# A change to a kernel

A Trainium2 kernel in Tile for eight cores. Each change is traced through the code before it is run; then its result is given, and at the end why.

## The inputs

From the reference program:

~~~python
D_MODEL = 1024
BATCH = 1
SEQ = 1024
DEPTH = 1
D_MIX = D_MODEL
NSA_HEADS = 8
NSA_KV_HEADS = 2
NSA_HEAD_DIM = 64
NSA_WIDTH = NSA_HEADS * NSA_HEAD_DIM
NSA_KV_WIDTH = NSA_KV_HEADS * NSA_HEAD_DIM
CMP_LEN = 32
CMP_STRIDE = 16
CMP_HIDDEN = 2 * NSA_HEAD_DIM
SLC_BLOCK = 64
SLC_TOPN = 16
WINDOW = 512
Q_BLOCK = 128
HG_HEADS = 4
HG_KEY_DIM = 128
HG_VAL_DIM = 128
HG_WIDTH = HG_HEADS * HG_VAL_DIM
HG_CHUNK = 64
ROPE_THETA = 500000.0
ROT_DIM = NSA_HEAD_DIM // 4
D_FF = 4 * D_MODEL
EPS = 1e-6
NEG = -1e30
IN_SPLITS = (NSA_WIDTH, NSA_KV_WIDTH, NSA_KV_WIDTH, NSA_KV_WIDTH, NSA_KV_WIDTH,
             NSA_KV_WIDTH, NSA_KV_WIDTH, NSA_HEADS * 3,
             HG_HEADS * HG_KEY_DIM, HG_HEADS * HG_KEY_DIM, HG_WIDTH, HG_WIDTH)
D_IN = sum(IN_SPLITS)
kernel_name = 'hymba_nsa_hgrn2_block'
_drawn_inputs = setup_float32
def setup_float32(seed: int = 0) -> dict:
    key = jax.random.key(0)
    ks = jax.random.split(key, 18)
    f32 = jnp.float32
    def w(k, shape, fan_in):
        return jax.random.normal(k, shape, f32) * fan_in ** -0.5
    def gain(k, shape):
        return 1.0 + 0.02 * jax.random.normal(k, shape, f32)
    L = DEPTH
    return {
        'x': jax.random.normal(ks[0], (BATCH, SEQ, D_MODEL), f32),
        'attn_norm': gain(ks[1], (L, D_MODEL)),
        'w_in': w(ks[2], (L, D_MODEL, D_IN), D_MODEL),
        'q_norm': gain(ks[3], (L, NSA_HEAD_DIM)),
        'k_norm': gain(ks[4], (L, NSA_HEAD_DIM)),
        'cmp_pe_k': 0.02 * jax.random.normal(ks[5], (L, CMP_LEN, NSA_HEAD_DIM), f32),
        'cmp_w1_k': w(ks[6], (L, CMP_LEN * NSA_HEAD_DIM, CMP_HIDDEN), CMP_LEN * NSA_HEAD_DIM),
        'cmp_w2_k': w(ks[7], (L, CMP_HIDDEN, NSA_HEAD_DIM), CMP_HIDDEN),
        'cmp_pe_v': 0.02 * jax.random.normal(ks[8], (L, CMP_LEN, NSA_HEAD_DIM), f32),
        'cmp_w1_v': w(ks[9], (L, CMP_LEN * NSA_HEAD_DIM, CMP_HIDDEN), CMP_LEN * NSA_HEAD_DIM),
        'cmp_w2_v': w(ks[10], (L, CMP_HIDDEN, NSA_HEAD_DIM), CMP_HIDDEN),
        'nsa_out_norm': gain(ks[11], (L, NSA_WIDTH)),
        'hgrn_lb': 0.5 * jax.random.normal(ks[12], (L + 1, HG_HEADS * HG_KEY_DIM), f32),
        'hgrn_out_norm': gain(ks[13], (L, HG_VAL_DIM)),
        'w_out': w(ks[14], (L, D_MIX, D_MODEL), D_MIX),
        'mlp_norm': gain(ks[15], (L, D_MODEL)),
        'w_mlp_in': w(ks[16], (L, D_MODEL, D_FF), D_MODEL),
        'w_mlp_out': w(ks[17], (L, D_FF, D_MODEL), D_FF),
    }
def setup_float32(seed=0):
    import zlib
    import numpy as np
    out = dict(_drawn_inputs(seed))
    spreads = {}
    factors = {'attn_norm': 3.052,
     'q_norm': 7.249,
     'k_norm': 8.0,
     'cmp_pe_k': 47.903,
     'nsa_out_norm': 36.96,
     'hgrn_out_norm': 7.829,
     'mlp_norm': 11.148,
     'cmp_pe_v': 8.0}
    for name, (base, spread) in spreads.items():
        noise = np.random.default_rng([zlib.crc32(name.encode()), seed]).standard_normal(out[name].shape)
        drawn = base * np.exp(spread * noise) if base else spread * noise
        out[name] = __import__('jax').numpy.asarray(drawn.astype(out[name].dtype))
    for name, factor in factors.items():
        out[name] = (out[name] * factor).astype(out[name].dtype)
    return out
def setup_inputs():
    return {k: jnp.asarray(v).astype(jnp.bfloat16) for k, v in setup_float32(0).items()}
~~~

## The kernel

This version passes the check below. Parts that the changes do not touch are left out, as marked.

~~~python
import numpy as np
import ml_dtypes
import concourse.bass as bass
import concourse.tile as tile
from concourse import mybir
F32 = mybir.dt.float32
F16 = mybir.dt.float16
BF = mybir.dt.bfloat16
U8 = mybir.dt.uint8
ALU = mybir.AluOpType
AF = mybir.ActivationFunctionType
AX = mybir.AxisListType
P = 128
S = 1024
D = 1024
NEG = -1e30
EPS = 1e-6
RG = [list(range(8))]
def input_shard_spec():
    return {}
def _consts():
    i = np.arange(128)
    ident = np.eye(128, dtype=np.float32)
    causal = np.where(i[None, :] > i[:, None], NEG, 0.0)
    causal_t = causal.T.copy()
    far = np.where(i[None, :] <= i[:, None], NEG, 0.0)
    far_t = far.T.copy()
# ... lines 28 to 33 left out
    cb = np.concatenate([ident, causal, causal_t, far, far_t], axis=1).astype(ml_dtypes.bfloat16)
# ... lines 35 to 49 left out
def kernel(tc, ins, outs):
# ... lines 51 to 54 left out
    k.cb_d = nc.inline_tensor(cb_np, name="cb")
# ... lines 56 to 58 left out
    k.pid = pid = nc.partition_id()
    k.wv = ins["w_in"][0].rearrange("(kt p) n -> p kt n", p=P)
    persist = tc.sbuf_pool(name="persist", bufs=1)
    pp = persist.__enter__()
    k.cb = pp.tile([P, 640], BF, name="cbt")
    k.ident = pp.tile([P, P], F16, name="ident16")
    k.y_send = pp.tile([P, 8, 256], F16, name="y_send")
    y_recv = pp.tile([P, 8, 256], F16, name="y_recv")
    k.xown = pp.tile([P, D], BF, name="xown")
    k.wout = pp.tile([P, 8, D], BF, name="wout")
    k.w1 = pp.tile([P, 8, 4096], BF, name="w1")
    k.g_attn = pp.tile([P, 8], BF, name="g_attn")
    k.g_attn32 = pp.tile([P, 8], F32, name="g_attn32")
    k.g_mlp = pp.tile([P, 8], BF, name="g_mlp")
    k.g_no = pp.tile([P, 4], BF, name="g_no")
    k.eps = pp.tile([P, 1], F32, name="epst")
# ... lines 75 to 83 left out
    persist.__exit__(None, None, None)
def _load_rows(k):
    nc, ins = k.nc, k.ins
    nc.sync.dma_start(out=k.xown[:], in_=ins["x"][0, bass.ds(k.pid * P, P), :])
    nc.sync.dma_start(out=k.g_mlp[:], in_=ins["mlp_norm"][0].rearrange("(kt p) -> p kt", p=P))
    nc.sync.dma_start(out=k.g_no[:], in_=ins["nsa_out_norm"][0].rearrange("(kt p) -> p kt", p=P))
    nc.sync.dma_start(out=k.wout[:], in_=ins["w_out"][0].rearrange("(kt p) n -> p kt n", p=P))
    w1v = ins["w_mlp_in"][0].rearrange("(kt p) n -> p kt n", p=P)
    for q in range(3):
        nc.sync.dma_start(out=k.w1[:, :, q * 1024:(q + 1) * 1024], in_=w1v[:, :, q * 1024:(q + 1) * 1024])
def _load_w1_last(k):
    w1v = k.ins["w_mlp_in"][0].rearrange("(kt p) n -> p kt n", p=P)
    k.nc.sync.dma_start(out=k.w1[:, :, 3072:4096], in_=w1v[:, :, 3072:4096])
def _rope(nc, eng, zg, r1, r2, ct, st):
    a, n = zg.shape[1], zg.shape[2]
    eng.tensor_tensor(out=r1, in0=zg[:, :, :, 0:16], in1=ct.unsqueeze(2).to_broadcast([P, a, n, 16]), op=ALU.mult)
    eng.tensor_tensor(out=r2[:, :, :, 0:8], in0=zg[:, :, :, 8:16], in1=st[:, :, 0:8].unsqueeze(2).to_broadcast([P, a, n, 8]), op=ALU.mult)
    eng.tensor_tensor(out=r2[:, :, :, 8:16], in0=zg[:, :, :, 0:8], in1=st[:, :, 8:16].unsqueeze(2).to_broadcast([P, a, n, 8]), op=ALU.mult)
    eng.tensor_tensor(out=zg[:, :, :, 0:16], in0=r1, in1=r2, op=ALU.add)
def _nsa(k):
    tc, nc, ins, wv, ident = k.tc, k.nc, k.ins, k.wv, k.ident
    pid = k.pid % 4
    grp = pid // 2
    nc.scalar.preload_act_table_set("natural_log_exp_and_others")
    with tc.sbuf_pool(name="nsa", bufs=1) as sp, tc.sbuf_pool(name="nsaw", bufs=2) as sw:
        wl = k.w1[:, :, 3072:3072 + 390]
        wg = sp.tile([P, 8, 390], F16, name="wg")
        xT = sp.tile([P, 8, S], BF, name="xT")
        x = ins["x"][0]
        nc.gpsimd.dma_start(out=k.g_attn[:], in_=ins["attn_norm"][0].rearrange("(kt p) -> p kt", p=P))
        nc.gpsimd.dma_start(out=wl[:, :, 384:390], in_=wv[:, :, bass.ds(pid * 6 + 1280, 6)])
        nc.scalar.dma_start(out=wl[:, :, 0:128], in_=wv[:, :, bass.ds(pid * 128, 128)])
        for dst, src in ((128, 2), (192, 4), (256, 3), (320, 5)):
            nc.scalar.dma_start(out=wl[:, :, dst:dst + 64], in_=wv[:, :, bass.ds(grp * 64 + (512 + 128 * src), 64)])
        for kt in range(8):
            nc.sync.dma_start_transpose(out=xT[:, kt, :], in_=x[:, kt * P:(kt + 1) * P])
        cf = sp.tile([P, 256], F32, name="cf_t")
        nc.sync.dma_start(out=k.cb[:], in_=k.cb_d[:])
        nc.sync.dma_start(out=cf[:], in_=k.cf_d[:])
        gqk = sp.tile([P, 2, 64], BF, name="gqk")
        nc.sync.dma_start(out=gqk[:, 0, :], in_=ins["q_norm"][0].partition_broadcast(P))
        nc.sync.dma_start(out=gqk[:, 1, :], in_=ins["k_norm"][0].partition_broadcast(P))
        _load_rows(k)
        identb = k.cb[:, 0:128]
        causal, causal_t, far, far_t = (k.cb[:, 128 * j:128 * (j + 1)] for j in range(1, 5))
        ctab = cf[:, 0:128].rearrange("p (r e) -> p r e", e=16)
        stab = cf[:, 128:256].rearrange("p (r e) -> p r e", e=16)
        ones = sp.tile([P, 512], BF, name="ones1")
        QA = sp.tile([P, 2, 2, S], F16, name="QA")
        TK = sp.tile([P, 2, S], F16, name="TK")
        V3 = sp.tile([P, 8, 2, 65], F16, name="V3")
        gt = sp.tile([P, 8, 4], F32, name="gt")
        nc.vector.memset(k.eps[:], EPS)
        nc.vector.memset(ones[:], 1.0)
        nc.vector.memset(QA[64:128, :, :, :], 0.0)
        nc.vector.memset(TK[64:128, :, :], 1.0)
        nc.gpsimd.memset(V3[:, :, :, 64:65], 1.0)
        nc.gpsimd.memset(k.y_send[:, :, 128:256], 0.0)
        nc.vector.tensor_copy(out=k.g_attn32[:], in_=k.g_attn[:])
        for kt in range(8):
            nc.vector.tensor_scalar(out=wg[:, kt, :], in0=wl[:, kt, :], scalar1=k.g_attn32[:, kt:kt + 1], scalar2=None, op0=ALU.mult)
        _load_w1_last(k)
        nc.vector.tensor_copy(out=ident[:], in_=identb)
        gB = sp.tile([P, 4, 64], F16, name="gB")
        nc.vector.tensor_scalar(out=gB[:, 0:2, :], in0=gqk[:, 0:1, :].to_broadcast([P, 2, 64]), scalar1=0.125, scalar2=None, op0=ALU.mult)
        nc.vector.tensor_copy(out=gB[:, 2:4, :], in_=gqk[:, 1:2, :].to_broadcast([P, 2, 64]))
        r8 = sp.tile([P, 8], F32, name="r8")
        e8 = sp.tile([P, 8], F32, name="e8")
        zg_all = sp.tile([P, 8, 4, 64], F16, name="zg_all")
        with tc.psum_pool(name="ps_n", bufs=1) as ps:
            seq = [0]
            def bank(nm, n, shape, dt=F32):
                seq[0] += 1
                return ps.tile(list(shape), dt, name=f"{nm}_{seq[0]}", offset=2048 * n)
            z = [bank("z", rt, (P, 512)) for rt in range(8)]
            for _ in range(11):
                nc.tensor.matmul(z[7][:], ones[:, 0:128], ones[:], start=True, stop=True, skip_group_check=True)
            xsqs = []
            for g in range(2):
                for kt in range(8):
                    if g == 0:
                        xsq = sw.tile([P, S], BF, name=f"xsq{kt}", bufs=1)
                        nc.scalar.activation(out=xsq[:], in_=xT[:, kt, :], func=AF.Square)
                        xsqs.append(xsq)
                    for rt in range(g * 4, g * 4 + 4):
                        ts = slice(rt * P, (rt + 1) * P)
                        nc.tensor.matmul(z[rt][:, 0:390], xT[:, kt, ts], wg[:, kt, :], start=(kt == 0), stop=(kt == 7), skip_group_check=True)
                    for rt in range(g * 4, g * 4 + 4):
                        ts = slice(rt * P, (rt + 1) * P)
                        nc.tensor.matmul(z[rt][:, 390:391], xsqs[kt][:, ts], ones[:, 0:1], start=False, stop=(kt == 7), skip_group_check=True)
            def norm(rt):
                zz = z[rt]
                nc.scalar.activation(out=r8[:, rt:rt + 1], in_=zz[:, 390:391], func=AF.Ln, scale=1.0 / D, bias=k.eps[:])
                nc.scalar.activation(out=r8[:, rt:rt + 1], in_=r8[:, rt:rt + 1], func=AF.Exp, scale=-0.5)
                nc.vector.tensor_scalar(out=e8[:, rt:rt + 1], in0=zz[:, 390:391], scalar1=EPS / D, scalar2=EPS * EPS, op0=ALU.mult, op1=ALU.add)
                sq = sw.tile([P, 4, 64], F32, tag="sq")
                ss = sw.tile([P, 4], F32, tag="ss")
                rr = sw.tile([P, 4], F32, tag="rr")
                zg = zg_all[:, rt:rt + 1]
                nc.scalar.activation(out=sq[:], in_=zz[:, 0:256].rearrange("p (a b) -> p a b", a=4), func=AF.Square)
                nc.vector.tensor_reduce(out=ss[:], in_=sq[:], axis=AX.X, op=ALU.add)
                nc.scalar.activation(out=rr[:], in_=ss[:], func=AF.Ln, scale=1.0 / 64, bias=e8[:, rt:rt + 1])
                nc.scalar.activation(out=rr[:], in_=rr[:], func=AF.Exp, scale=-0.5)
                nc.vector.tensor_tensor(out=zg[:, 0], in0=zz[:, 0:256].rearrange("p (a b) -> p a b", a=4),
                                        in1=rr[:].unsqueeze(2).to_broadcast([P, 4, 64]), op=ALU.mult)
                nc.scalar.activation(out=V3[:, rt, :, 0:64], in_=zz[:, 256:384].rearrange("p (a b) -> p a b", a=2), func=AF.Copy, scale=r8[:, rt:rt + 1])
                nc.vector.tensor_scalar(out=gt[:, rt, :].rearrange("p (h b) -> p h b", h=2),
                                        in0=zz[:, 384:390].rearrange("p (h b) -> p h b", h=2)[:, :, 1:3],
                                        scalar1=r8[:, rt:rt + 1], scalar2=-80.0, op0=ALU.mult, op1=ALU.max)
                nc.vector.tensor_tensor(out=zg[:, 0], in0=zg[:, 0], in1=gB[:], op=ALU.mult)
            def rope(r0, r1_, eng):
                n = r1_ - r0
                t1 = sw.tile([P, n, 4, 16], F32, tag="r1")
                t2 = sw.tile([P, n, 4, 16], F32, tag="r2")
                _rope(nc, eng, zg_all[:, r0:r1_], t1[:], t2[:], ctab[:, r0:r1_, :], stab[:, r0:r1_, :])
            rot = {"sn": 0, "st": 0}
            def qkv(rt):
                ts = slice(rt * P, (rt + 1) * P)
                pT = bank("pT", rt, (64, 4, P), F16)
                for j in range(4):
                    nc.tensor.transpose(out=pT[:, j, :], in_=zg_all[:, rt, j, :], identity=ident[:])
                nc.vector.tensor_copy(out=QA[0:64, :, :, ts], in_=pT[:, 0:2, :].unsqueeze(1).to_broadcast([64, 2, 2, P]))
                nc.scalar.copy(out=TK[0:64, :, ts], in_=pT[:, 2:4, :])
            def attn(rt, late):
                ts = slice(rt * P, (rt + 1) * P)
                O = bank("O", 3, (P, 4, 65))
                for b in range(2):
                    k0 = 0 if b == 0 else max(0, rt - 4)
                    nb = rt + 1 - k0
                    nch = (nb + 3) // 4
                    nm = sw.tile([P, 3, 2], F32, tag="nm", bufs=4)
                    for ci in range(nch):
                        c0, c1 = ci * 4, min(nb, ci * 4 + 4)
                        last = c1 == nb
                        fm = b == 1 and rt >= 4 and ci == 0
                        Sn = bank("Sn", (0, 4)[rot["sn"] % 2] if late else 0, (P, 2, 512))
                        rot["sn"] += 1
                        for h in range(2):
                            nc.tensor.matmul(Sn[:, h, 0:(c1 - c0) * P], QA[:, b, h, ts], TK[:, b, (k0 + c0) * P:(k0 + c1) * P],
                                             start=True, stop=not (last or fm))
                            if fm:
                                nc.tensor.matmul(Sn[:, h, 0:P], identb, far, start=False, stop=not last)
                            if last:
                                nc.tensor.matmul(Sn[:, h, (c1 - c0 - 1) * P:(c1 - c0) * P], identb, causal, start=False, stop=True)
                        nc.vector.tensor_reduce(out=nm[:, ci, :], in_=Sn[:, :, 0:(c1 - c0) * P], axis=AX.X, op=ALU.max, negate=True)
                    mx = nm[:, 0, :]
                    if nch == 2:
                        nc.vector.tensor_tensor(out=nm[:, 2, :], in0=nm[:, 0, :], in1=nm[:, 1, :], op=ALU.min)
                        mx = nm[:, 2, :]
                    for half, eng in ((0, nc.vector), (1, nc.gpsimd)):
                        hs = slice(half * 64, half * 64 + 64)
                        eng.tensor_tensor(out=QA[64:128, b, :, rt * P + half * 64:rt * P + half * 64 + 64],
                                          in0=ident[hs, hs].unsqueeze(1).to_broadcast([64, 2, 64]),
                                          in1=mx[hs, :].unsqueeze(2).to_broadcast([64, 2, 64]), op=ALU.mult)
                    for h in range(2):
                        PT = sw.tile([P, 8, P], F16, tag="PT", bufs=3)
                        for c0 in range(0, nb, 4):
                            c1 = min(nb, c0 + 4)
                            ST = bank("ST", (2, 6, 7)[rot["st"] % 3] if late else 2, (P, 4, P))
                            rot["st"] += 1
                            for kb in range(c0, c1):
                                mk = causal_t if kb == nb - 1 else (far_t if (b == 1 and rt >= 4 and kb == 0) else None)
                                nc.tensor.matmul(ST[:, kb - c0, :], TK[:, b, (k0 + kb) * P:(k0 + kb + 1) * P], QA[:, b, h, ts],
                                                 start=True, stop=mk is None)
                                if mk is not None:
                                    nc.tensor.matmul(ST[:, kb - c0, :], identb, mk, start=False, stop=True)
                            nc.scalar.activation(out=PT[:, c0:c1, :], in_=ST[:, 0:c1 - c0, :], func=AF.Exp)
                        for kb in range(nb):
                            nc.tensor.matmul(O[:, h * 2 + b, :], PT[:, kb, :], V3[:, k0 + kb, b, :], start=(kb == 0), stop=(kb == nb - 1))
                eg = sw.tile([P, 4], F32, tag="eg")
                co = sw.tile([P, 4], F32, tag="co")
                om = sw.tile([P, 4, 64], F32, tag="om")
                nc.scalar.activation(out=eg[:], in_=gt[:, rt, :], func=AF.Exp, scale=-1.0)
                nc.vector.scalar_tensor_tensor(out=co[:].unsqueeze(2), in0=eg[:].unsqueeze(2), scalar=1.0, in1=O[:, :, 64:65], op0=ALU.add, op1=ALU.mult)
                nc.vector.reciprocal(out=co[:], in_=co[:])
                nc.vector.tensor_tensor(out=om[:], in0=O[:, :, 0:64], in1=co[:].unsqueeze(2).to_broadcast([P, 4, 64]), op=ALU.mult)
                omv = om[:].rearrange("p (h b) d -> p h b d", h=2)
                nc.gpsimd.tensor_tensor(out=k.y_send[:, rt, 0:128].rearrange("p (h d) -> p h d", h=2), in0=omv[:, :, 0, :], in1=omv[:, :, 1, :], op=ALU.add)
            for rt in range(4):
                norm(rt)
                if rt < 2:
                    rope(rt, rt + 1, nc.vector)
                    qkv(rt)
            rope(2, 4, nc.gpsimd)
            qkv(2)
            qkv(3)
            attn(0, False)
            attn(1, False)
            for rt in range(4, 8):
                norm(rt)
            rope(4, 6, nc.gpsimd)
            rope(6, 8, nc.gpsimd)
            for rt in range(4, 8):
                qkv(rt)
            for rt in (3, 4, 5, 6, 7, 2):
                attn(rt, True)
def _hgrn(k):
    tc, nc, ins, wv, ident = k.tc, k.nc, k.ins, k.wv, k.ident
    hd = k.pid % 4
    grp = hd // 2
    nc.scalar.preload_act_table_set("natural_log_exp_and_others")
    with tc.sbuf_pool(name="hg", bufs=1) as sp, tc.sbuf_pool(name="hgw", bufs=2) as sw:
        wls = [k.w1[:, :, 3072 + 256 * j:3072 + 256 * j + 262] for j in range(3)]
        wg = sp.tile([P, 8, 774], F16, name="wgh")
        xT = sp.tile([P, 8, S], BF, name="xTh")
        x = ins["x"][0]
        nc.gpsimd.dma_start(out=k.g_attn[:], in_=ins["attn_norm"][0].rearrange("(kt p) -> p kt", p=P))
        for a in range(2):
            nc.scalar.dma_start(out=wls[0][:, :, a * P:(a + 1) * P], in_=wv[:, :, bass.ds(hd * P + (1304 + 512 * a), P)])
        for kt in range(8):
            nc.sync.dma_start_transpose(out=xT[:, kt, :], in_=x[:, kt * P:(kt + 1) * P])
        for j, off in ((0, 1304 + 1024), (1, 1304 + 1536)):
            nc.sync.dma_start(out=wls[1][:, :, j * P:(j + 1) * P], in_=wv[:, :, bass.ds(hd * P + off, P)])
# ... lines 297 to 300 left out
        lbt = sp.tile([P, 2], BF, name="lbt")
        for j in range(2):
            nc.sync.dma_start(out=lbt[:, j:j + 1], in_=ins["hgrn_lb"][j:j + 1, bass.ds(hd * P, P)].rearrange("a p -> p a"))
        go = sp.tile([P, P], BF, name="go")
        nc.sync.dma_start(out=go[:], in_=ins["hgrn_out_norm"][0].partition_broadcast(P))
        nc.sync.dma_start(out=k.cb[:], in_=k.cb_d[:])
        lm = sp.tile([P, 7, 64], U8, name="lm_t")
        nc.sync.dma_start(out=lm[:].rearrange("p a b -> p (a b)"), in_=k.lm_d[:])
        cf = sp.tile([P, 256], F32, name="cf_h")
        nc.sync.dma_start(out=cf[:], in_=k.cf_d[:])
        gqk = sp.tile([P, 2, 64], BF, name="gqkh")
        nc.sync.dma_start(out=gqk[:, 0, :], in_=ins["q_norm"][0].partition_broadcast(P))
        nc.sync.dma_start(out=gqk[:, 1, :], in_=ins["k_norm"][0].partition_broadcast(P))
        w1c = sp.tile([P, 2, 16, 128], BF, name="w1c")
        nc.sync.dma_start(out=w1c[:, 0], in_=ins["cmp_w1_k"][0].rearrange("(j p) n -> p j n", p=P))
        nc.sync.dma_start(out=w1c[:, 1], in_=ins["cmp_w1_v"][0].rearrange("(j p) n -> p j n", p=P))
        w2c = sp.tile([P, 2, 64], BF, name="w2c")
        nc.sync.dma_start(out=w2c[:, 0, :], in_=ins["cmp_w2_k"][0])
        nc.sync.dma_start(out=w2c[:, 1, :], in_=ins["cmp_w2_v"][0])
        pe = sp.tile([P, 2, 16], BF, name="pe")
        nc.sync.dma_start(out=pe[:, 0, :], in_=ins["cmp_pe_k"][0].rearrange("(j a) d -> (a d) j", a=2))
        nc.sync.dma_start(out=pe[:, 1, :], in_=ins["cmp_pe_v"][0].rearrange("(j a) d -> (a d) j", a=2))
        cm = sp.tile([P, 1536], BF, name="cm_t")
# ... lines 324 to 326 left out
        identb = k.cb[:, 0:128]
        ctab = cf[:, 0:128].rearrange("p (r e) -> p r e", e=16)
        stab = cf[:, 128:256].rearrange("p (r e) -> p r e", e=16)
        mh = sp.tile([P, 64], F32, name="mhalf")
        ones = sp.tile([P, 512], BF, name="onesb")
        avg = sp.tile([P, 1], F32, name="avg")
        QC = sp.tile([P, 2, S], F16, name="QC")
        TC = sp.tile([P, 2, S], F16, name="TC")
        kcA = sp.tile([P, P], F16, name="kcA")
        vcA = sp.tile([P, 65], F16, name="vcA")
# ... lines 337 to 347 left out
        for j, (c0, c1) in enumerate(((0, 256), (256, 512), (512, 774))):
# ... lines 349 to 352 left out
        gB = sp.tile([P, 3, 64], F16, name="gBh")
        nc.vector.tensor_scalar(out=gB[:, 0:2, :], in0=gqk[:, 0:1, :].to_broadcast([P, 2, 64]), scalar1=0.125, scalar2=None, op0=ALU.mult)
        nc.vector.tensor_copy(out=gB[:, 2:3, :], in_=gqk[:, 1:2, :])
        th = sp.tile([P, 6], F32, name="lbth")
        tot = sp.tile([P, 2048], F16, name="tot")
        Q0 = sp.tile([P, S], F16, name="Q0")
        Qb = sp.tile([P, S], F16, name="Qb")
        K0 = sp.tile([P, S], F16, name="K0")
        Kb = sp.tile([P, S], F16, name="Kb")
        VG = sp.tile([P, 8, 2 * P], F16, name="VG")
        V = VG[:, :, 0:P]
        GU = sp.tile([P, 8, P], F16, name="GU")
        G = sp.tile([P, 8, P], F32, name="G")
        SG = sp.tile([P, 8, P], F16, name="SG")
        one = sp.tile([P, 1], F32, name="one")
        nc.vector.memset(one[:], 1.0)
        AT = sp.tile([P, 8, P], F16, name="AT")
        rb = sp.tile([P, S], F32, name="rb")
        r8 = sp.tile([P, 8], F32, name="r8h")
        rh8 = sp.tile([P, 8], F32, name="rh8")
        gt = sp.tile([P, 8, 6], F32, name="gth")
        zc = sp.tile([P, 8, 262], F16, name="zc")
        sqc = sp.tile([P, 8, 3, 64], BF, name="sqc")
        zg_all = sp.tile([P, 8, 3, 64], F16, name="zgh")
        Pc = sp.tile([P, 2, S], F16, name="Pc")
        ST = sp.tile([P, 4, P], F32, name="St")
        S16 = sp.tile([P, 8, P], F16, name="S16")
        KN = sp.tile([P, 8, P], F16, name="KN")
        tc32 = sp.tile([P, 8], F32, name="tc32")
        ssum = sp.tile([P, 8], F32, name="ssum")
        rr8 = sp.tile([P, 8], F32, name="rrh")
        with tc.psum_pool(name="ps_h", bufs=1) as ps:
            seq = [0]
            rot = {"pl": [0, [0, 1]], "f1": [0, [2, 3]], "f2": [0, [6, 7]], "f3": [0, [4, 5]]}
            def at(nm, n, shape=(P, 512), dt=F32):
                seq[0] += 1
                return ps.tile(list(shape), dt, name=f"{nm}_{seq[0]}", offset=2048 * n)
            def bank(tag, shape=(P, 512), dt=F32):
                r = rot[tag]
                r[0] += 1
                return at(tag, r[1][r[0] % 2], shape, dt)
# ... lines 394 to 399 left out
            for kt in range(8):
                xsq = sw.tile([P, S], BF, tag="xsq")
# ... lines 402 to 419 left out
            for n in range(2):
                sl = slice(n * 512, (n + 1) * 512)
                uf = sw.tile([P, 512], F32, tag="u", bufs=3, name="uf")
# ... lines 423 to 426 left out
                uq = sw.tile([P, 512], F32, tag="u", bufs=3, name="uq")
                t2 = sw.tile([P, 512], F32, tag="u", bufs=3, name="t2")
# ... lines 429 to 442 left out
            for t in tanhs:
                tc.add_manual_dep(pre.ins, t.ins.name, order)
            def after_pre(i):
                tc.add_manual_dep(i.ins, pre.ins.name, order)
            def vg(rp):
                pv = bank("f1", (P, 2, 256))
                for a in range(2):
                    rt = rp * 2 + a
                    for kt in range(8):
                        nc.tensor.matmul(pv[:, a, :], xT[:, kt, rt * P:(rt + 1) * P], wg[:, kt, 2 * P:4 * P], start=(kt == 0), stop=(kt == 7))
                for a in range(2):
                    rt = rp * 2 + a
                    nc.scalar.activation(out=VG[:, rt, :], in_=pv[:, a, :], func=AF.Copy, scale=r8[:, rt:rt + 1])
            def cproj(rt):
                zz = bank("f2")
                for kt in range(8):
                    nc.tensor.matmul(zz[:, 0:262], xT[:, kt, rt * P:(rt + 1) * P], wg[:, kt, 512:774], start=(kt == 0), stop=(kt == 7))
                nc.scalar.activation(out=zc[:, rt, :], in_=zz[:, 0:262], func=AF.Copy, scale=r8[:, rt:rt + 1])
                nc.scalar.activation(out=sqc[:, rt], in_=zz[:, 0:192].rearrange("p (a b) -> p a b", a=3), func=AF.Square, scale=r8[:, rt:rt + 1])
            def cnorm(g):
# ... lines 463 to 465 left out
                ss = sw.tile([P, 6], F32, tag="ss")
# ... lines 467 to 472 left out
                r1 = sw.tile([P, 2, 3, 16], F32, tag="r1")
                r2 = sw.tile([P, 2, 3, 16], F32, tag="r2")
# ... lines 475 to 483 left out
            def compress(b):
# ... lines 485 to 490 left out
                bias = sw.tile([P, 2], F32, tag="bias")
                tht = sw.tile([P, 63], F32, tag="tht")
                zz = sw.tile([P, 63], F32, tag="zzc")
                hdn = sw.tile([P, 63], F16, tag="hdn")
# ... lines 495 to 508 left out
            def cattn(h):
# ... lines 510 to 513 left out
                nm = sw.tile([P, 8], F32, tag="nmc")
# ... lines 515 to 527 left out
            def cout():
                eg = sw.tile([P, 8, 2], F32, tag="egc")
                nc.scalar.activation(out=eg[:], in_=gt[:].rearrange("p r (h b) -> p r h b", b=3)[:, :, :, 0], func=AF.Exp, scale=-1.0)
                for q in range(4):
                    O = bank("f2", (P, 2, 2, 65))
# ... lines 533 to 536 left out
                    co = sw.tile([P, 2, 2], F32, tag="coc")
# ... lines 538 to 540 left out
                    nc.vector.tensor_tensor(out=k.y_send[:, q * 2:q * 2 + 2, 128:256].rearrange("p a (h d) -> p a h d", h=2),
                                            in0=O[:, :, :, 0:64], in1=co[:].unsqueeze(3).to_broadcast([P, 2, 2, 64]), op=ALU.mult)
            def level(l, n):
                base = sum(S >> i for i in range(l))
                m = 1 << l
# ... lines 546 to 609 left out
            for n in range(2):
# ... lines 611 to 615 left out
                sq = sw.tile([P, 4, P], F32, tag="u", bufs=3, name="sqo")
# ... lines 617 to 625 left out
def _rows(k, y_recv, out):
    tc, nc, ins, ident = k.tc, k.nc, k.ins, k.ident
    identb = k.cb[:, 0:128]
    with tc.sbuf_pool(name="rows", bufs=1, reuse_waits="tile") as rp, tc.psum_pool(name="ps_r", bufs=2) as ps:
        w2 = rp.tile([P, 32, D], BF, name="w2")
# ... lines 631 to 638 left out
        junk = rp.tile([P, D], F16, name="junk_r")
        ss = rp.tile([P, 4], F32, name="ss_r")
        r = rp.tile([P, 4], F32, name="r_r")
        yn = rp.tile([P, 4, P], F16, name="yn")
        yT = rp.tile([P, 8, P], F16, name="yT")
        t1 = rp.tile([P, D], F32, name="t1")
        x1 = rp.tile([P, D], F32, name="x1")
        x1b = rp.tile([P, D], BF, name="x1b")
        h2T = rp.tile([P, 8, P], BF, name="h2T")
        hid = rp.tile([P, 32, P], BF, name="hid")
        fin = rp.tile([P, 4, 256], BF, name="fin")
        allo = rp.tile([P, 4, 8, 256], BF, name="allo")
        wu = rp.tile([P, 512], BF, name="wu")
        nc.vector.memset(wu[:], 1.0)
        pw = ps.tile([P, 512], F32, tag="po0", name="pw")
        for _ in range(16):
            nc.tensor.matmul(pw[:], wu[:, 0:P], wu[:], start=True, stop=True)
        pth = ps.tile([P, 4, P], F16, tag="pt")
# ... lines 657 to 660 left out
        ptn = ps.tile([P, 4, P], F16, tag="pt")
# ... lines 662 to 668 left out
        for part in (1, 0):
            for n in range(2):
                po = ps.tile([P, 512], F32, tag=f"po{part}", name=f"po{part}{n}")
# ... lines 672 to 678 left out
                else:
                    nc.vector.scalar_tensor_tensor(out=x1b[:, sl], in0=po[:], scalar=r[:, 0:1], in1=t1[:, sl], op0=ALU.mult, op1=ALU.add)
                    nc.vector.scalar_tensor_tensor(out=x1[:, sl], in0=po[:], scalar=r[:, 0:1], in1=t1[:, sl], op0=ALU.mult, op1=ALU.add)
                    pt2 = ps.tile([P, 4, P], BF, tag="pt")
# ... lines 683 to 690 left out
        for hg in range(8):
            ph = ps.tile([P, 4, P], F32, tag=f"po{hg % 2}", name="ph")
# ... lines 693 to 696 left out
            rl = rp.tile([P, 4, P], F32, tag=f"rl{hg % 2}")
# ... lines 698 to 700 left out
        for n in range(4):
            po = ps.tile([P, 256], F32, tag="pm")
# ... lines 703 to 712 left out
~~~

## The check

Each version is built for the chip and then run in the instruction-level simulator with its race detector on. The run must end, and the outputs must be finite and agree with the reference within bounds. A version can fail by a data race, a semaphore race, a deadlock, NaN or inf, wrong values, a read of memory that it has not written, or a refusal by the build. The simulator fills memory that was never written with NaN and refuses most reads of bytes that still belong to an earlier tile. Tile gives a tile its slot at its first write; tiles of one tag take their slots in the order in which the code first writes them, while other ready work may be reordered; a deadlock over slots is found when the kernel is built.

## Change 1, to the kernel above

~~~diff
--- before.py
+++ after.py
@@ -106,17 +106,23 @@
     grp = pid // 2
     nc.scalar.preload_act_table_set("natural_log_exp_and_others")
     with tc.sbuf_pool(name="nsa", bufs=1) as sp, tc.sbuf_pool(name="nsaw", bufs=2) as sw:
-        wl = k.w1[:, :, 3072:3072 + 390]
+        wq = k.w1[:, :, 3072:3200]
+        wkv = k.w1[:, :, 3200:3736]
         wg = sp.tile([P, 8, 390], F16, name="wg")
         xT = sp.tile([P, 8, S], BF, name="xT")
         x = ins["x"][0]
+        def load_x(kt):
+            nc.sync.dma_start_transpose(out=xT[:, kt, :], in_=x[:, kt * P:(kt + 1) * P])
+        def load_kv(h):
+            nc.sync.dma_start(out=wkv[:, h * 4:h * 4 + 4, :], in_=wv[:, h * 4:h * 4 + 4, 768:1304])
         nc.gpsimd.dma_start(out=k.g_attn[:], in_=ins["attn_norm"][0].rearrange("(kt p) -> p kt", p=P))
-        nc.gpsimd.dma_start(out=wl[:, :, 384:390], in_=wv[:, :, bass.ds(pid * 6 + 1280, 6)])
-        nc.scalar.dma_start(out=wl[:, :, 0:128], in_=wv[:, :, bass.ds(pid * 128, 128)])
-        for dst, src in ((128, 2), (192, 4), (256, 3), (320, 5)):
-            nc.scalar.dma_start(out=wl[:, :, dst:dst + 64], in_=wv[:, :, bass.ds(grp * 64 + (512 + 128 * src), 64)])
-        for kt in range(8):
-            nc.sync.dma_start_transpose(out=xT[:, kt, :], in_=x[:, kt * P:(kt + 1) * P])
+        load_kv(0)
+        nc.scalar.dma_start(out=wq, in_=wv[:, :, bass.ds(pid * 128, 128)])
+        load_x(0)
+        load_x(1)
+        load_kv(1)
+        for kt in range(2, 8):
+            load_x(kt)
         cf = sp.tile([P, 256], F32, name="cf_t")
         nc.sync.dma_start(out=k.cb[:], in_=k.cb_d[:])
         nc.sync.dma_start(out=cf[:], in_=k.cf_d[:])
@@ -125,7 +131,7 @@
         nc.sync.dma_start(out=gqk[:, 1, :], in_=ins["k_norm"][0].partition_broadcast(P))
         _load_rows(k)
         identb = k.cb[:, 0:128]
-        causal, causal_t, far, far_t = (k.cb[:, 128 * j:128 * (j + 1)] for j in range(1, 5))
+        causal, far = k.cb[:, 128:256], k.cb[:, 384:512]
         ctab = cf[:, 0:128].rearrange("p (r e) -> p r e", e=16)
         stab = cf[:, 128:256].rearrange("p (r e) -> p r e", e=16)
         ones = sp.tile([P, 512], BF, name="ones1")
@@ -133,15 +139,22 @@
         TK = sp.tile([P, 2, S], F16, name="TK")
         V3 = sp.tile([P, 8, 2, 65], F16, name="V3")
         gt = sp.tile([P, 8, 4], F32, name="gt")
+        eg = sp.tile([P, 8, 4], F32, name="eg")
+        nc.vector.memset(ones[:], 1.0)
         nc.vector.memset(k.eps[:], EPS)
-        nc.vector.memset(ones[:], 1.0)
-        nc.vector.memset(QA[64:128, :, :, :], 0.0)
-        nc.vector.memset(TK[64:128, :, :], 1.0)
+        nc.vector.tensor_copy(out=k.g_attn32[:], in_=k.g_attn[:])
+        kv5 = wkv[:, :, 0:512].rearrange("p kt (b t g d) -> p kt b t g d", b=2, t=2, g=2)
+        for kt in range(8):
+            gk = k.g_attn32[:, kt:kt + 1]
+            for t in range(2):
+                nc.vector.tensor_scalar(out=wg[:, kt, 128 + 128 * t:256 + 128 * t].rearrange("p (b g d) -> p b g d", b=2, g=1),
+                                        in0=kv5[:, kt, :, t, bass.ds(grp, 1), :], scalar1=gk, scalar2=None, op0=ALU.mult)
+            nc.vector.tensor_scalar(out=wg[:, kt, 384:390], in0=wkv[:, kt, bass.ds(pid * 6 + 512, 6)], scalar1=gk, scalar2=None, op0=ALU.mult)
+            nc.vector.tensor_scalar(out=wg[:, kt, 0:128], in0=wq[:, kt, :], scalar1=gk, scalar2=None, op0=ALU.mult)
+        nc.gpsimd.memset(QA[64:128, :, :, :], 0.0)
+        nc.gpsimd.memset(TK[64:128, :, :], 1.0)
         nc.gpsimd.memset(V3[:, :, :, 64:65], 1.0)
         nc.gpsimd.memset(k.y_send[:, :, 128:256], 0.0)
-        nc.vector.tensor_copy(out=k.g_attn32[:], in_=k.g_attn[:])
-        for kt in range(8):
-            nc.vector.tensor_scalar(out=wg[:, kt, :], in0=wl[:, kt, :], scalar1=k.g_attn32[:, kt:kt + 1], scalar2=None, op0=ALU.mult)
         _load_w1_last(k)
         nc.vector.tensor_copy(out=ident[:], in_=identb)
         gB = sp.tile([P, 4, 64], F16, name="gB")
@@ -156,41 +169,46 @@
                 seq[0] += 1
                 return ps.tile(list(shape), dt, name=f"{nm}_{seq[0]}", offset=2048 * n)
             z = [bank("z", rt, (P, 512)) for rt in range(8)]
-            for _ in range(11):
+            for _ in range(13):
                 nc.tensor.matmul(z[7][:], ones[:, 0:128], ones[:], start=True, stop=True, skip_group_check=True)
             xsqs = []
+            for kt in range(8):
+                xsq = sw.tile([P, S], BF, name=f"xsq{kt}", bufs=1)
+                nc.scalar.activation(out=xsq[:], in_=xT[:, kt, :], func=AF.Square)
+                xsqs.append(xsq)
+            def proj(kt, g):
+                for rt in range(g * 4, g * 4 + 4):
+                    ts = slice(rt * P, (rt + 1) * P)
+                    nc.tensor.matmul(z[rt][:, 0:390], xT[:, kt, ts], wg[:, kt, :], start=(kt == 0), stop=(kt == 7), skip_group_check=True)
+                for rt in range(g * 4, g * 4 + 4):
+                    ts = slice(rt * P, (rt + 1) * P)
+                    nc.tensor.matmul(z[rt][:, 390:391], xsqs[kt][:, ts], ones[:, 0:1], start=False, stop=(kt == 7), skip_group_check=True)
+            for kt in range(4):
+                proj(kt, 0)
+                proj(kt, 1)
             for g in range(2):
-                for kt in range(8):
-                    if g == 0:
-                        xsq = sw.tile([P, S], BF, name=f"xsq{kt}", bufs=1)
-                        nc.scalar.activation(out=xsq[:], in_=xT[:, kt, :], func=AF.Square)
-                        xsqs.append(xsq)
-                    for rt in range(g * 4, g * 4 + 4):
-                        ts = slice(rt * P, (rt + 1) * P)
-                        nc.tensor.matmul(z[rt][:, 0:390], xT[:, kt, ts], wg[:, kt, :], start=(kt == 0), stop=(kt == 7), skip_group_check=True)
-                    for rt in range(g * 4, g * 4 + 4):
-                        ts = slice(rt * P, (rt + 1) * P)
-                        nc.tensor.matmul(z[rt][:, 390:391], xsqs[kt][:, ts], ones[:, 0:1], start=False, stop=(kt == 7), skip_group_check=True)
+                for kt in range(4, 8):
+                    proj(kt, g)
             def norm(rt):
                 zz = z[rt]
-                nc.scalar.activation(out=r8[:, rt:rt + 1], in_=zz[:, 390:391], func=AF.Ln, scale=1.0 / D, bias=k.eps[:])
-                nc.scalar.activation(out=r8[:, rt:rt + 1], in_=r8[:, rt:rt + 1], func=AF.Exp, scale=-0.5)
-                nc.vector.tensor_scalar(out=e8[:, rt:rt + 1], in0=zz[:, 390:391], scalar1=EPS / D, scalar2=EPS * EPS, op0=ALU.mult, op1=ALU.add)
                 sq = sw.tile([P, 4, 64], F32, tag="sq")
                 ss = sw.tile([P, 4], F32, tag="ss")
                 rr = sw.tile([P, 4], F32, tag="rr")
                 zg = zg_all[:, rt:rt + 1]
                 nc.scalar.activation(out=sq[:], in_=zz[:, 0:256].rearrange("p (a b) -> p a b", a=4), func=AF.Square)
+                nc.vector.tensor_scalar(out=e8[:, rt:rt + 1], in0=zz[:, 390:391], scalar1=EPS / D, scalar2=EPS * EPS, op0=ALU.mult, op1=ALU.add)
                 nc.vector.tensor_reduce(out=ss[:], in_=sq[:], axis=AX.X, op=ALU.add)
                 nc.scalar.activation(out=rr[:], in_=ss[:], func=AF.Ln, scale=1.0 / 64, bias=e8[:, rt:rt + 1])
                 nc.scalar.activation(out=rr[:], in_=rr[:], func=AF.Exp, scale=-0.5)
                 nc.vector.tensor_tensor(out=zg[:, 0], in0=zz[:, 0:256].rearrange("p (a b) -> p a b", a=4),
                                         in1=rr[:].unsqueeze(2).to_broadcast([P, 4, 64]), op=ALU.mult)
+                (nc.vector if rt < 4 else nc.gpsimd).tensor_tensor(out=zg[:, 0], in0=zg[:, 0], in1=gB[:], op=ALU.mult)
+                nc.scalar.activation(out=r8[:, rt:rt + 1], in_=zz[:, 390:391], func=AF.Ln, scale=1.0 / D, bias=k.eps[:])
+                nc.scalar.activation(out=r8[:, rt:rt + 1], in_=r8[:, rt:rt + 1], func=AF.Exp, scale=-0.5)
                 nc.scalar.activation(out=V3[:, rt, :, 0:64], in_=zz[:, 256:384].rearrange("p (a b) -> p a b", a=2), func=AF.Copy, scale=r8[:, rt:rt + 1])
                 nc.vector.tensor_scalar(out=gt[:, rt, :].rearrange("p (h b) -> p h b", h=2),
                                         in0=zz[:, 384:390].rearrange("p (h b) -> p h b", h=2)[:, :, 1:3],
                                         scalar1=r8[:, rt:rt + 1], scalar2=-80.0, op0=ALU.mult, op1=ALU.max)
-                nc.vector.tensor_tensor(out=zg[:, 0], in0=zg[:, 0], in1=gB[:], op=ALU.mult)
             def rope(r0, r1_, eng):
                 n = r1_ - r0
                 t1 = sw.tile([P, n, 4, 16], F32, tag="r1")
@@ -202,81 +220,151 @@
                 pT = bank("pT", rt, (64, 4, P), F16)
                 for j in range(4):
                     nc.tensor.transpose(out=pT[:, j, :], in_=zg_all[:, rt, j, :], identity=ident[:])
-                nc.vector.tensor_copy(out=QA[0:64, :, :, ts], in_=pT[:, 0:2, :].unsqueeze(1).to_broadcast([64, 2, 2, P]))
                 nc.scalar.copy(out=TK[0:64, :, ts], in_=pT[:, 2:4, :])
-            def attn(rt, late):
+                if rt < 2:
+                    nc.vector.tensor_copy(out=QA[0:64, :, :, ts], in_=pT[:, 0:2, :].unsqueeze(1).to_broadcast([64, 2, 2, P]))
+                else:
+                    nc.vector.tensor_copy(out=QA[0:64, 0, :, ts], in_=pT[:, 0:2, :])
+                    nc.gpsimd.tensor_copy(out=QA[0:64, 1, :, ts], in_=QA[0:64, 0, :, ts])
+            Os = {}
+            def unit(rt, lanes, late, final):
                 ts = slice(rt * P, (rt + 1) * P)
-                O = bank("O", 3, (P, 4, 65))
-                for b in range(2):
-                    k0 = 0 if b == 0 else max(0, rt - 4)
-                    nb = rt + 1 - k0
-                    nch = (nb + 3) // 4
-                    nm = sw.tile([P, 3, 2], F32, tag="nm", bufs=4)
-                    for ci in range(nch):
-                        c0, c1 = ci * 4, min(nb, ci * 4 + 4)
-                        last = c1 == nb
-                        fm = b == 1 and rt >= 4 and ci == 0
-                        Sn = bank("Sn", (0, 4)[rot["sn"] % 2] if late else 0, (P, 2, 512))
-                        rot["sn"] += 1
-                        for h in range(2):
-                            nc.tensor.matmul(Sn[:, h, 0:(c1 - c0) * P], QA[:, b, h, ts], TK[:, b, (k0 + c0) * P:(k0 + c1) * P],
-                                             start=True, stop=not (last or fm))
-                            if fm:
-                                nc.tensor.matmul(Sn[:, h, 0:P], identb, far, start=False, stop=not last)
-                            if last:
-                                nc.tensor.matmul(Sn[:, h, (c1 - c0 - 1) * P:(c1 - c0) * P], identb, causal, start=False, stop=True)
-                        nc.vector.tensor_reduce(out=nm[:, ci, :], in_=Sn[:, :, 0:(c1 - c0) * P], axis=AX.X, op=ALU.max, negate=True)
-                    mx = nm[:, 0, :]
+                L = len(lanes)
+                b0 = lanes[0][0]
+                one_b = all(b == b0 for b, h in lanes)
+                k0 = max(0, rt - 4) if (one_b and b0 == 1) else 0
+                nb = rt + 1 - k0
+                far_on = one_b and b0 == 1 and rt >= 4
+                per = 4 if one_b else nb
+                nch = (nb + per - 1) // per
+                nm = sw.tile([P, 3, 4], F32, tag="nm", bufs=4)
+                A = []
+                def chunk(ci):
+                    c0, c1 = ci * per, min(nb, ci * per + per)
+                    last = c1 == nb
+                    fm = far_on and ci == 0
+                    Sn = bank("Sn", (0, 4)[rot["sn"] % 2] if late else 0, (P, L, 1024 // L))
+                    rot["sn"] += 1
+                    for j, (b, h) in enumerate(lanes):
+                        nc.tensor.matmul(Sn[:, j, 0:(c1 - c0) * P], QA[:, b, h, ts], TK[:, b, (k0 + c0) * P:(k0 + c1) * P],
+                                         start=True, stop=not (last or fm), skip_group_check=True)
+                        if fm:
+                            nc.tensor.matmul(Sn[:, j, 0:P], identb, far, start=False, stop=not last, skip_group_check=True)
+                        if last:
+                            nc.tensor.matmul(Sn[:, j, (c1 - c0 - 1) * P:(c1 - c0) * P], identb, causal, start=False, stop=True, skip_group_check=True)
+                    nc.vector.tensor_reduce(out=nm[:, ci, 0:L], in_=Sn[:, :, 0:(c1 - c0) * P], axis=AX.X, op=ALU.max, negate=True)
+                for ci in range(nch):
+                    A.append(lambda ci=ci: chunk(ci))
+                def diag():
+                    mx = nm[:, 0, 0:L]
                     if nch == 2:
-                        nc.vector.tensor_tensor(out=nm[:, 2, :], in0=nm[:, 0, :], in1=nm[:, 1, :], op=ALU.min)
-                        mx = nm[:, 2, :]
+                        nc.vector.tensor_tensor(out=nm[:, 2, 0:L], in0=nm[:, 0, 0:L], in1=nm[:, 1, 0:L], op=ALU.min)
+                        mx = nm[:, 2, 0:L]
                     for half, eng in ((0, nc.vector), (1, nc.gpsimd)):
                         hs = slice(half * 64, half * 64 + 64)
-                        eng.tensor_tensor(out=QA[64:128, b, :, rt * P + half * 64:rt * P + half * 64 + 64],
-                                          in0=ident[hs, hs].unsqueeze(1).to_broadcast([64, 2, 64]),
-                                          in1=mx[hs, :].unsqueeze(2).to_broadcast([64, 2, 64]), op=ALU.mult)
-                    for h in range(2):
-                        PT = sw.tile([P, 8, P], F16, tag="PT", bufs=3)
-                        for c0 in range(0, nb, 4):
-                            c1 = min(nb, c0 + 4)
-                            ST = bank("ST", (2, 6, 7)[rot["st"] % 3] if late else 2, (P, 4, P))
-                            rot["st"] += 1
-                            for kb in range(c0, c1):
-                                mk = causal_t if kb == nb - 1 else (far_t if (b == 1 and rt >= 4 and kb == 0) else None)
-                                nc.tensor.matmul(ST[:, kb - c0, :], TK[:, b, (k0 + kb) * P:(k0 + kb + 1) * P], QA[:, b, h, ts],
-                                                 start=True, stop=mk is None)
-                                if mk is not None:
-                                    nc.tensor.matmul(ST[:, kb - c0, :], identb, mk, start=False, stop=True)
-                            nc.scalar.activation(out=PT[:, c0:c1, :], in_=ST[:, 0:c1 - c0, :], func=AF.Exp)
-                        for kb in range(nb):
-                            nc.tensor.matmul(O[:, h * 2 + b, :], PT[:, kb, :], V3[:, k0 + kb, b, :], start=(kb == 0), stop=(kb == nb - 1))
-                eg = sw.tile([P, 4], F32, tag="eg")
+                        qs = slice(rt * P + half * 64, rt * P + half * 64 + 64)
+                        if one_b:
+                            dst = QA[64:128, b0, :, qs]
+                        else:
+                            dst = QA[64:128, :, :, qs].rearrange("p b h q -> p (b h) q")
+                        eng.tensor_tensor(out=dst, in0=ident[hs, hs].unsqueeze(1).to_broadcast([64, L, 64]),
+                                          in1=mx[hs, :].unsqueeze(2).to_broadcast([64, L, 64]), op=ALU.mult)
+                blocks = [(j, nb - 1) for j in range(L)]
+                if far_on:
+                    blocks += [(j, 0) for j in range(L)]
+                mid = [kb for kb in range(nb - 1) if not (far_on and kb == 0)]
+                blocks += [(j, kb) for j in range(L) for kb in mid]
+                PT = sw.tile([P, 16, P], F16, tag="PT", bufs=3)
+                where = {blk: i for i, blk in enumerate(blocks)}
+                B = []
+                def st(c0):
+                    c1 = min(len(blocks), c0 + 4)
+                    T = bank("ST", (2, 6, 7)[rot["st"] % 3] if late else 2, (P, 4, P))
+                    rot["st"] += 1
+                    for i in range(c0, c1):
+                        j, kb = blocks[i]
+                        b, h = lanes[j]
+                        nc.tensor.matmul(T[:, i - c0, :], TK[:, b, (k0 + kb) * P:(k0 + kb + 1) * P], QA[:, b, h, ts], start=True, stop=True)
+                    nc.scalar.activation(out=PT[:, c0:c1, :], in_=T[:, 0:c1 - c0, :], func=AF.Exp)
+                    if c0 == 0:
+                        nc.gpsimd.affine_select(out=PT[:, 0:L, :], in_=PT[:, 0:L, :], pattern=[[0, L], [1, P]], compare_op=ALU.is_ge,
+                                                fill=0.0, base=0, channel_multiplier=-1)
+                        if far_on:
+                            nc.gpsimd.affine_select(out=PT[:, L:2 * L, :], in_=PT[:, L:2 * L, :], pattern=[[0, L], [-1, P]], compare_op=ALU.is_gt,
+                                                    fill=0.0, base=0, channel_multiplier=1)
+                def pv(j):
+                    if rt not in Os:
+                        Os[rt] = bank("O", 3, (P, 4, 65))
+                    b, h = lanes[j]
+                    ks = sorted(range(nb), key=lambda kb: -where[j, kb])
+                    for n, kb in enumerate(ks):
+                        nc.tensor.matmul(Os[rt][:, h * 2 + b, :], PT[:, where[j, kb], :], V3[:, k0 + kb, b, :],
+                                         start=(n == 0), stop=(n == nb - 1), skip_group_check=True)
+                for c0 in range(0, len(blocks), 4):
+                    B.append(lambda c0=c0: st(c0))
+                C = [lambda j=j: pv(j) for j in range(L)]
+                if final:
+                    C.append(lambda: combine(rt))
+                return A, diag, B, C
+            def combine(rt):
+                O = Os[rt]
                 co = sw.tile([P, 4], F32, tag="co")
                 om = sw.tile([P, 4, 64], F32, tag="om")
-                nc.scalar.activation(out=eg[:], in_=gt[:, rt, :], func=AF.Exp, scale=-1.0)
-                nc.vector.scalar_tensor_tensor(out=co[:].unsqueeze(2), in0=eg[:].unsqueeze(2), scalar=1.0, in1=O[:, :, 64:65], op0=ALU.add, op1=ALU.mult)
+                nc.vector.scalar_tensor_tensor(out=co[:].unsqueeze(2), in0=eg[:, rt, :].unsqueeze(2), scalar=1.0, in1=O[:, :, 64:65], op0=ALU.add, op1=ALU.mult)
                 nc.vector.reciprocal(out=co[:], in_=co[:])
                 nc.vector.tensor_tensor(out=om[:], in0=O[:, :, 0:64], in1=co[:].unsqueeze(2).to_broadcast([P, 4, 64]), op=ALU.mult)
                 omv = om[:].rearrange("p (h b) d -> p h b d", h=2)
                 nc.gpsimd.tensor_tensor(out=k.y_send[:, rt, 0:128].rearrange("p (h d) -> p h d", h=2), in0=omv[:, :, 0, :], in1=omv[:, :, 1, :], op=ALU.add)
+            def pipeline(units, ahead):
+                for i in range(ahead):
+                    if i < len(units):
+                        for f in units[i][0]:
+                            f()
+                        units[i][1]()
+                carry = []
+                for i, (A, dg, B, C) in enumerate(units):
+                    nxt = []
+                    if i + ahead < len(units):
+                        nxt = list(units[i + ahead][0]) + [units[i + ahead][1]]
+                    mine = B + carry
+                    carry = C
+                    n = max(len(mine), len(nxt))
+                    for s in range(n):
+                        if s < len(nxt):
+                            nxt[s]()
+                        if s < len(B):
+                            B[s]()
+                        if s + len(B) < len(mine):
+                            mine[s + len(B)]()
+                    for f in mine[len(B) + n:]:
+                        f()
+                for f in carry:
+                    f()
+            both = [(0, 0), (0, 1), (1, 0), (1, 1)]
             for rt in range(4):
                 norm(rt)
                 if rt < 2:
                     rope(rt, rt + 1, nc.vector)
                     qkv(rt)
+                if rt == 1:
+                    nc.scalar.activation(out=eg[:, 0:2], in_=gt[:, 0:2], func=AF.Exp, scale=-1.0)
             rope(2, 4, nc.gpsimd)
             qkv(2)
             qkv(3)
-            attn(0, False)
-            attn(1, False)
+            nc.scalar.activation(out=eg[:, 2:4], in_=gt[:, 2:4], func=AF.Exp, scale=-1.0)
+            pipeline([unit(0, both, False, True), unit(1, both, False, True)], 1)
             for rt in range(4, 8):
                 norm(rt)
-            rope(4, 6, nc.gpsimd)
-            rope(6, 8, nc.gpsimd)
+                if rt % 2:
+                    rope(rt - 1, rt + 1, nc.gpsimd)
+            nc.scalar.activation(out=eg[:, 4:8], in_=gt[:, 4:8], func=AF.Exp, scale=-1.0)
             for rt in range(4, 8):
                 qkv(rt)
+            us = []
             for rt in (3, 4, 5, 6, 7, 2):
-                attn(rt, True)
+                us.append(unit(rt, both[0:2], True, False))
+                us.append(unit(rt, both[2:4], True, True))
+            pipeline(us, 2)
 def _hgrn(k):
     tc, nc, ins, wv, ident = k.tc, k.nc, k.ins, k.wv, k.ident
     hd = k.pid % 4
~~~

### Trace

1. The hunks, in order.
- Loads: `wl` becomes `wq` (w1 columns 3072:3200) and `wkv` (3200:3736). Loads are split by kt halves among the x transposes.
- `causal_t`, `far_t` go. `eg` becomes [P,8,4]. Scaling into `wg` selects the group by `bass.ds(grp, 1)` on VectorE. The QA and TK memsets move to GpSimd.
- Projection: 13 warm matmuls, all `xsq` first, `proj(kt, g)` with both g for kt 0–3.
- `norm`: reordered, with the gain multiply on GpSimd for rt ≥ 4.
- `qkv`: for rt ≥ 2, `QA[0:64, 1, :, ts]` is copied by GpSimd.
- `attn` becomes `unit`, `combine`, `pipeline`. Sn is (P,L,1024//L), PT doubles, and masks after Exp use `affine_select`. Banks are 0/4 (Sn), 2/6/7 (ST) and 3 (O).

2. Weight columns. The k and v sources 2,3,4,5 start at 512+128·src = 768, 896, 1024, 1152, and the gates at 1280. With base 768, (b t g d) gives b stride 256 and t stride 128. So t=0 writes `wg` 128:192 from src 2 and 192:256 from src 4. t=1 writes 256:320 from src 3 and 320:384 from src 5. This matches the removed table. Gates: 1280−768 = 512, hence `pid * 6 + 512`; the last read is 512+18+6 = 536, the width of `wkv`. Both sides of the copy are [P,2,1,64].

3. Are those staging bytes overwritten early? `_load_rows` writes 0:3072 only. `_load_w1_last` writes 3072:4096 and is traced after all scaling reads, so Tile orders it. Both halves of `wkv` are written by `load_kv(0)` and `load_kv(1)`, each before its reads. The transposes all stay on the SP queue, one stream.

4. Projection accumulation. Each rt has its own bank. At kt=0 `start=True` on 0:390 clears the whole bank's bits; column 390 with `start=False` then overwrites (the Trainium skill, PSUM page: the clear covers the 2 KiB bank). At kt=1..7 both ranges add, and no other start hits that bank. z[7] had its bits set by the warm matmuls; its own kt=0 start clears them. Interleaving g=0 with g=1 changes nothing.

5. Engines and memory. The GpSimd additions touch `zg_all`, `gB`, QA, TK and PT, all SBUF. The new `gpsimd.tensor_copy` reads QA rather than pT. `affine_select` works on PT in SBUF. In `diag` the two inputs share the partitions of `hs`, so start quadrants agree. Every `eg` slice is written (0:2, 2:4, 4:8) before its `combine`.

6. Space: PT grows from 3·2048 to 3·4096 bytes, plus 6 KiB. Persist is near 92 KiB, nsa near 43 KiB and nsaw near 34 KiB, well under 208 KiB.

7. Slots and banks. Twelve late units call `sw.tile` up front, with nm bufs=4 and PT bufs=3. Would that deadlock? Slots come at first write. With ahead=2 at most about three nm tiles live. PT of unit i is read in iteration i+1 by the carried C, so two live. O at bank 3: units 0 and 1 (rt 3) fill it, `combine(3)` is carried into iteration 2, and unit 2's pv (rt 4) comes in iteration 3. The order is free of a cycle.

8. Pipeline coverage. Early, ahead=1: unit 0's A and diag, then with i=0 nxt = [A1, diag1] and B0 has one element (4 blocks). With i=1, B1 has 8 blocks in two st calls and carry holds 5 items: n=2, s=0,1 run carry items 0,1, and `mine[len(B) + n:]` runs the remaining 3. Nothing is dropped. The last carry is flushed.

9. Sn with L=4: shape (P,4,256), two lanes per bank. Lane 0's two matmuls end before lane 1's start clears that bank's bits, so its data stays. rt=1 uses exactly 256 columns. For L=2, rt=4, b=1: nb=5, chunk 0 adds `far` with stop, chunk 1 adds `causal`. All read columns are written.

10. Mask geometry. PT has key on partitions and query on columns. The causal select keeps q−k ≥ 0; the far select keeps k−q > 0, the complement of `far` (masked where key ≤ q). For far_on, slots 0:2 are diagonal and 2:4 far, all in the first ST, so `c0 == 0` covers them. The L=4 diagonals fill 0:4. The maps are right.

11. What does Exp now receive at masked places? Formerly `causal_t` and `far_t` added −1e30 to ST before Exp. Now ST is `start=True, stop=True` with no mask, then `nc.scalar.activation(out=PT[:, c0:c1, :], in_=T..., func=AF.Exp)` stores F16. The subtracted maximum, though, still comes from Sn with `causal` and `far` added, hence from allowed keys only. A masked key may score above that maximum, and nothing bounds the difference.

12. Sizes from the inputs. q and k are RMS-normalised over 64, multiplied by gains near 7.249 and 8, with 0.125 folded into `gB`. A score is about 7.25·8·0.125 = 7.25 times a dot product with standard deviation near 8, so about 58. RoPE keeps lengths. Row 0 allows key 0 only, so its maximum is S(0,0); the 127 other keys of that diagonal block differ with deviation near 80. F16 ends at 65504, exponent 11.1; fp32 exp ends near 88.7. Many of the 127 pass the first and some the second. So inf is written to PT in unit rt=0, and again in later diagonal and far blocks with few allowed keys or large scores.

13. Does a line remove the inf before use? `affine_select(... fill=0.0 ...)` replaces exactly the masked places, and pv reads PT after it. If it selects rather than multiplies, the output stays finite and right. If it multiplies, inf·0 gives NaN. Either way inf stands in PT between the two instructions; the Trainium skill does not say how the select treats it.

14. Unmasked places: S−max ≤ about 0 up to F16 rounding of the maximum (≈0.1 at 200), which cancels against the ones column of V3. No new loss there.

15. Weighing. Addresses, banks, slots and operand rules close. The one certain event is overflow of Exp on masked scores, met first in the rt=0 diagonal block; the mask that used to stop it was moved behind Exp. A check that counts non-finite values on the way should report it. The way to a pass is that only the output is judged and `affine_select` discards the inf. The forecast is inf on the way, with real room for a pass.

Verdict before the run: it produces NaN or inf (chance of passing: 36 in 100).

### Result

The version produced NaN or inf.

~~~text
concourse.bass_interp.WorkerFailure: Worker process crashed during simulation: 1 (exit code 1), 2 (exit code 1), 3 (exit code 1), 4 (exit code 1)
Worker 1 raised bass_rust.NonfiniteError: dt.float32@ST_15_504_set:[[512, 128], [1, 512]]_acted has 84 nonfinite elements, 0.128173828125%
(The other workers' errors are in this exception's `raised`, and on stderr.)
~~~

## Trying a fix

Steps 11 and 12 found it: `ST_15` is the first score tile of the rt=0 unit, four diagonal blocks. Exp turns 84 of its 65536 unmasked-yet-forbidden scores nonfinite in float32, before `affine_select`. The -1e30 must be added before Exp.

~~~diff
--- before.py
+++ after.py
@@ -132,5 +132,5 @@
         _load_rows(k)
         identb = k.cb[:, 0:128]
-        causal, far = k.cb[:, 128:256], k.cb[:, 384:512]
+        causal, causal_t, far, far_t = (k.cb[:, 128 * j:128 * (j + 1)] for j in range(1, 5))
         ctab = cf[:, 0:128].rearrange("p (r e) -> p r e", e=16)
         stab = cf[:, 128:256].rearrange("p (r e) -> p r e", e=16)
@@ -285,12 +285,9 @@
                         j, kb = blocks[i]
                         b, h = lanes[j]
-                        nc.tensor.matmul(T[:, i - c0, :], TK[:, b, (k0 + kb) * P:(k0 + kb + 1) * P], QA[:, b, h, ts], start=True, stop=True)
+                        mk = causal_t if kb == nb - 1 else (far_t if far_on and kb == 0 else None)
+                        nc.tensor.matmul(T[:, i - c0, :], TK[:, b, (k0 + kb) * P:(k0 + kb + 1) * P], QA[:, b, h, ts], start=True, stop=mk is None)
+                        if mk is not None:
+                            nc.tensor.matmul(T[:, i - c0, :], identb, mk, start=False, stop=True)
                     nc.scalar.activation(out=PT[:, c0:c1, :], in_=T[:, 0:c1 - c0, :], func=AF.Exp)
-                    if c0 == 0:
-                        nc.gpsimd.affine_select(out=PT[:, 0:L, :], in_=PT[:, 0:L, :], pattern=[[0, L], [1, P]], compare_op=ALU.is_ge,
-                                                fill=0.0, base=0, channel_multiplier=-1)
-                        if far_on:
-                            nc.gpsimd.affine_select(out=PT[:, L:2 * L, :], in_=PT[:, L:2 * L, :], pattern=[[0, L], [-1, P]], compare_op=ALU.is_gt,
-                                                    fill=0.0, base=0, channel_multiplier=1)
                 def pv(j):
                     if rt not in Os:
~~~

Every diagonal and far block gets its -1e30 in PSUM before Exp, so masked places become 0 and the others stay near or below 1; the two selects then have nothing left to do. Each mask matmul follows its own block's start and precedes the next one, so the bank's bits are right. No space is added. The risk is a second fault in the pipeline, the dynamic slices or the GpSimd work, hidden by this early stop. Chance of passing: 84 in 100.

The patched version passed the check.

The run confirms the cause: with -1e30 in PSUM before Exp, the check passes; the patched version was not run on a chip. The patch cures the fault and gives up the masking on GpSimd; the mask matmuls return to TensorE. "84 of its 65536 unmasked-yet-forbidden scores" is false: 65536 is the whole tile, and 4·8128 = 32512 of its scores are forbidden. Removing the selects was not tested alone.

## Why change 1 failed

The rule is that an Exp result must be finite where it is computed, even if a later instruction discards it. It comes from the message. Before the change, `mk` added -1e30 to every masked block ahead of Exp.

On a chip only the checker objects (not run): the code names exactly the masked places for `fill=0.0` before `pv` reads them.

The trace in hindsight. The forecast was right, by the real cause: steps 11 and 12 decided it, and rt=0 is confirmed by `ST_15`.

Step 8 is false at "n=2, s=0,1 run carry items 0,1, and `mine[len(B) + n:]` runs the remaining 3". `n = max(len(mine), len(nxt))` is max(2+5, 0) = 7, so s=0 to 4 run all five carried items and the last slice is empty; its conclusion that nothing is dropped holds.

Step 13 left open whether the select multiplies. The failing run stopped at Exp and the patched version has no select, so neither run settles that. The results do settle that some masked scores pass the fp32 limit, and that the simulator judges values on the way. No second fault showed in the patched version.

To carry over. When a mask is moved from before Exp to after it while the subtracted maximum still covers only allowed entries, compute from the input scales how far a masked score can exceed that maximum, and compare it with about 88.7, the fp32 limit of Exp, and with the limit of the output's dtype where that is lower: about 11.1 for an F16 tile such as `PT`.
